# A change to a kernel

A Trainium2 kernel in raw Bass. Each change is traced through the code before it is run; then its result is given, and at the end why.

## The inputs

From the reference program:

~~~python
D_MODEL = 1024
BATCH = 1
SEQ = 1024
DEPTH = 2
GRID_W = 64
CTX_LEN = 256
HEAD_DIM = 64
A_HEADS = (3 * D_MODEL) // (8 * HEAD_DIM)
A_WIDTH = A_HEADS * HEAD_DIM
B_WIDTH = D_MODEL // 4
HYENA_ORDER = 2
C_HEADS = (3 * D_MODEL) // (8 * HEAD_DIM)
C_KV_HEADS = 2
C_WIDTH = C_HEADS * HEAD_DIM
C_KV_WIDTH = C_KV_HEADS * HEAD_DIM
MIX_WIDTH = A_WIDTH + B_WIDTH + C_WIDTH
SPLIT_SIZES = (A_WIDTH, A_WIDTH, A_WIDTH, A_WIDTH, (HYENA_ORDER + 1) * B_WIDTH, B_WIDTH, C_WIDTH, C_KV_WIDTH, C_KV_WIDTH, C_WIDTH)
IN_WIDTH = 4 * A_WIDTH + (HYENA_ORDER + 2) * B_WIDTH + 2 * C_WIDTH + 2 * C_KV_WIDTH
NA_KH = 8
NA_KW = 16
WINDOW = 128
C_BLOCK = 128
ROPE_BASE = 10000.0
HY_EMB = 33
HY_BANDS = (HY_EMB - 1) // 2
HY_FILTER_WIDTH = 64
HY_SHORT = 3
HY_FAST_DECAY = 0.3
HY_SLOW_DECAY = 1.5
HY_TARGET = 1e-2
RMS_EPS = 1e-6
NEG_INF = -1e30
kernel_name = 'hybrid_natten_hyena_swa_prefix_block'
_drawn_inputs = setup_inputs
def setup_inputs(seed: int = 0) -> dict:
    key = jax.random.key(seed)
    ks = jax.random.split(key, 22)
    f32 = jnp.float32
    def nrm(k, shape, s):
        return s * jax.random.normal(k, shape, f32)
    return {
        'x': nrm(ks[0], (BATCH, SEQ, D_MODEL), 1.0),
        'c': nrm(ks[1], (BATCH, D_MODEL), 1.0),
        'ctx': nrm(ks[2], (BATCH, CTX_LEN, D_MODEL), 1.0),
        'c_ctx': nrm(ks[3], (D_MODEL,), 1.0),
        'norm_g': 1.0 + nrm(ks[4], (DEPTH, D_MODEL), 0.02),
        'w_ada': nrm(ks[5], (DEPTH, D_MODEL, 3 * D_MODEL), 0.5 * D_MODEL ** -0.5),
        'b_ada': nrm(ks[6], (DEPTH, 3 * D_MODEL), 0.01),
        'w_in': nrm(ks[7], (DEPTH, D_MODEL, IN_WIDTH), D_MODEL ** -0.5),
        'w_out': nrm(ks[8], (DEPTH, MIX_WIDTH, D_MODEL), MIX_WIDTH ** -0.5),
        'na_rpb': nrm(ks[9], (DEPTH, A_HEADS, 2 * NA_KH - 1, 2 * NA_KW - 1), 0.1),
        'hy_conv_w': nrm(ks[10], (DEPTH, HY_SHORT, (HYENA_ORDER + 1) * B_WIDTH), HY_SHORT ** -0.5),
        'hy_conv_b': nrm(ks[11], (DEPTH, (HYENA_ORDER + 1) * B_WIDTH), 0.01),
        'hy_w1': nrm(ks[12], (DEPTH, HY_EMB, HY_FILTER_WIDTH), 1.0),
        'hy_b1': nrm(ks[13], (DEPTH, HY_FILTER_WIDTH), 0.1),
        'hy_freq1': 1.0 + nrm(ks[14], (DEPTH, HY_FILTER_WIDTH), 0.01),
        'hy_w2': nrm(ks[15], (DEPTH, HY_FILTER_WIDTH, HY_FILTER_WIDTH), HY_FILTER_WIDTH ** -0.5),
        'hy_b2': nrm(ks[16], (DEPTH, HY_FILTER_WIDTH), 0.1),
        'hy_freq2': 1.0 + nrm(ks[17], (DEPTH, HY_FILTER_WIDTH), 0.01),
        'hy_w3': nrm(ks[18], (DEPTH, HY_FILTER_WIDTH, 2 * HYENA_ORDER * B_WIDTH), HY_FILTER_WIDTH ** -0.5),
        'hy_d': nrm(ks[19], (DEPTH, HYENA_ORDER, B_WIDTH), 0.3),
        'sink': nrm(ks[20], (DEPTH, C_HEADS), 1.0),
        'final_g': 1.0 + nrm(ks[21], (D_MODEL,), 0.02),
    }
def setup_inputs(seed=0):
    import zlib
    import numpy as np
    out = dict(_drawn_inputs(seed))
    spreads = {}
    factors = {'ctx': 3.101,
     'norm_g': 4.897,
     'b_ada': 3.219,
     'na_rpb': 53.8,
     'hy_conv_b': 5.076,
     'hy_freq1': 2.859,
     'hy_freq2': 8.0,
     'sink': 8.0,
     'final_g': 7.619}
    for name, (base, spread) in spreads.items():
        noise = np.random.default_rng([zlib.crc32(name.encode()), seed]).standard_normal(out[name].shape)
        drawn = base * np.exp(spread * noise) if base else spread * noise
        out[name] = jnp.asarray(drawn.astype(out[name].dtype))
    for name, factor in factors.items():
        out[name] = (out[name] * factor).astype(out[name].dtype)
    return out
~~~

## The kernel

This version passes the check below. Parts that the changes do not touch are left out, as marked.

~~~python
import math
from contextlib import ExitStack
# ... lines 3 to 9 stand in the diff
D = 1024
KC = D // P
SEQ, CTX = 1024, 256
TOK = SEQ + CTX
NT, NTC = SEQ // P, CTX // P
DEPTH = 2
GRID = 64
CH = 256
HD = 64
QSCALE = HD ** -0.5
EPS = 1e-6
NEG = -1e30
LOWEST = -3.0e38
N_ADA, N_PB, N_Q, N_K, N_V, N_G, N_OUT = 24, 6, 6, 4, 4, 8, 8
RING = 4
N_EARLY = 2 * KC
# ... lines 26 to 43 stand in the diff
assert len(STREAM) % RING == 0 and all(i % 2 == 0 for (_, name, b), i in STREAM_AT.items() if b == 0 and name in ("pb", "out"))
MIX_B, MIX_A, MIX_C = 0, 2, 5
C_HEAD_ORDER = (0, 3, 1, 4, 2, 5)
# ... lines 47 to 66 left out
    pos = np.arange(SEQ)
# ... lines 68 to 80 left out
    cols = np.where(ok, 0, NEG)
    cols = np.concatenate([cols, cols]).astype(np.float32)
# ... lines 83 to 91 left out
def filter_tables(L):
# ... lines 93 to 99 left out
    lo, hi = math.log(1e-2) / 1.5, math.log(1e-2) / 0.3
    deltas = np.abs(np.linspace(lo, hi, CH, dtype=np.float32)).astype(np.float64)
    dec = np.exp(-t.astype(np.float64)[:, None] * deltas[None])
    late = dec[back]
    late[0] = 0.0
    both = np.concatenate([dec, late], 0).reshape(2 * L // P, P, CH)
    return feats, both.transpose(1, 0, 2).astype(np.float32)
def build(nc, A):
    ctx = ExitStack()
# ... lines 109 to 119 stand in the diff
        silu_c = sb("silu_c", [P, KC, 2])
        norm_g = sb("norm_g", [P, DEPTH + 1, KC])
        b_ada = sb("b_ada", [P, DEPTH, N_ADA])
        ada = sb("ada", [P, DEPTH, N_ADA, 2])
# ... lines 124 to 130 stand in the diff
            n = int(np.prod(shape))
            assert start + n <= R_SIZE, (start, shape)
            v = region[:, start:start + n]
            if len(shape) == 2:
# ... lines 135 to 138 left out
        sq = view(9216, 2, TOK)
        sq_sum = view(11776, TOK)
# ... lines 141 to 156 left out
        prod = view(23296, 2, 2, 2 * CH)
        mlp = [view(1024 * i, SEQ) for i in range(3)]
        feats = view(3072, SEQ)
# ... lines 160 to 166 stand in the diff
        t_raw = view(10240, 6, 14, GRID)
        rope_cs = view(10240, 2, SEQ)
        rope_t = view(12288, 2, SEQ)
# ... lines 170 to 174 left out
        q_st = view(24064, 2, 2, P)
        o_sb = view(24576, 2, P)
        m_cols = view(24832, GRID)
# ... lines 178 to 183 stand in the diff
        def sem(name):
            return ctx.enter_context(nc.semaphore(name))
        L2 = range(DEPTH)
# ... lines 187 to 194 stand in the diff
        sq_ready = [sem(f"sq_ready{l}") for l in range(DEPTH + 1)]
        sq_used = [sem(f"sq_used{l}") for l in range(DEPTH + 1)]
        ms_mm, ms_ready, std_ready = sem("ms_mm"), sem("ms_ready"), sem("std_ready")
        ada_ready, scaled, h_ready = sem("ada_ready"), per_layer("scaled"), per_layer("h_ready")
        pads_set, dft_in, pc_ready, conv_ready = sem("pads_set"), per_layer("dft_in"), per_layer("pc_ready"), per_layer("conv_ready")
        tp_ready, tp_taken = per_layer("tp_ready"), per_layer("tp_taken")
        net_in = per_layer("net_in")
        fl_in, dec_in, drow_in = per_layer("fl_in"), per_layer("dec_in"), per_layer("drow_in")
        mlp_mm, arg_ready, hid_ready = per_layer("mlp_mm"), per_layer("arg_ready"), per_layer("hid_ready")
        tap_mm, tap_ready, tsq_ready, tsq_used = (per_layer(x) for x in ("tap_mm", "tap_ready", "tsq_ready", "tsq_used"))
        en_ready, rt_ready = per_layer("en_ready"), per_layer("rt_ready")
# ... lines 206 to 211 stand in the diff
        es_ready, pt_ready, pt_dve, pt_act = sem("es_ready"), sem("pt_ready"), sem("pt_dve"), sem("pt_act")
        o_ready, on_ready, ot_ready, ot_taken = sem("o_ready"), sem("on_ready"), sem("ot_ready"), sem("ot_taken")
        unit_step = sem("unit_step")
        g_mm, g_taken, mix_gated = (per_layer(x) for x in ("g_mm", "g_taken", "mix_gated"))
        g_stored = [[sem(f"g_stored{l}_{b}") for b in range(2)] for l in L2]
        g_in_in = [[sem(f"g_in_in{l}_{b}") for b in range(2)] for l in L2]
        xin_in = [[sem(f"xin_in{l}_{b}") for b in range(2)] for l in L2]
        x_stored, fin_ready = sem("x_stored"), sem("fin_ready")
# ... lines 220 to 232 left out
            def join(self):
                for s, n in self.open.values():
                    self.eng.wait_ge(s, n)
                self.open = {}
        def ntok(l):
            return TOK if l == 0 else SEQ
        def norm_parts(n):
            return [(0, SEQ), (SEQ, TOK)][:1 if n == SEQ else 2]
        def groups(n):
# ... lines 242 to 248 stand in the diff
            return STREAM_AT[l, stage, 0]
        FILLS = [[(2, 2, 3, 0, 3), (0, 2, 3, 0, 3), (0, 1, 1, 1, 2), (0, 1, 1, 1, 2)], [(2, 2, 2, 0, 3), (0, 2, 2, 0, 4)]]
        def time_tiles(l):
# ... lines 252 to 254 left out
        def jobs(l):
            main = [(False, o, NS_MAIN, NT) for o in range(2)]
            return main + ([(True, o, NS_CTX, NTC) for o in range(2)] if l == 0 else [])
        def q_tiles(l):
            near = {0: 0, 1: 0, 6: 4, 7: 4}
# ... lines 260 to 266 stand in the diff
        def sinks_of(tiles, units):
            return sum(tiles[k // 2][0] == "C" for k in range(units))
        before = [(0, 0, 0)]
        for l in L2:
            tiles = q_tiles(l)
            u, c, st = before[-1]
            before.append((u + 6 * len(tiles), c + 3 * sinks_of(tiles, 2 * len(tiles)), st + 3 * steps_of(tiles)))
        def chunks(tile):
            first, n = tile[5:]
            return [(i * P, NT + i) for i in range(NTC)] + [(CTX + i * P, first + i) for i in range(n)]
        block = ctx.enter_context(nc.Block())
        @block.sync
# ... lines 279 to 286 stand in the diff
                for s in range(RING):
                    sp.wait_ge(block_done, i * RING + (s + 1 - RING))
                    sp.dma_start(ring[:, s].rearrange("p k m -> p (k m)"),
                                 A["weights"][bass.ds(i * RING + s, 1)].rearrange("a p f -> (a p) f")
                                 ).then_inc(slot_in[s], 16)
        @block.gpsimd
        def _(pool):
            g = nc.gpsimd
# ... lines 295 to 302 stand in the diff
                pool.dma_start(dst, src).then_inc(consts_in, 16)
            for l in L2:
                if l:
                    pool.wait_ge(block_taken, taken_before(l, "pb"))
                else:
                    pool.wait_ge(early_done, KC)
                pool.dma_start(w12[:], A["w12"][l]).then_inc(net_in[l], 16)
# ... lines 310 to 321 left out
                for ji, (isctx, o, ns, nt) in enumerate(jobs(l)):
# ... lines 323 to 331 left out
                    for s in range(ns):
                        pr_a, pr_b = prod[:, conv_n % 2, 0], prod[:, conv_n % 2, 1]
                        x_n += 1
                        conv_n += 1
                        pool.wait_ge(prod_ready[l], conv_n)
                        pool.wait_ge(x_taken[l], x_n)
# ... lines 338 to 363 stand in the diff
                    pool.dma_start(x_in[:, m % 2], A["x_mid" if l else "x_blocks"][m]).then_inc(xin_in[l][m % 2], 16)
                    if l == 0 and m >= 1:
                        pool.wait_ge(block_taken, taken_before(l, "out") + m)
                        pool.dma_start(A["x_mid"][m - 1], act_t[:, m - 1]).then_inc(x_stored, 16)
                if l == 0:
                    pool.wait_ge(block_taken, taken_before(l, "end"))
                    pool.dma_start(A["x_mid"][KC - 1], act_t[:, KC - 1]).then_inc(x_stored, 16)
# ... lines 371 to 376 left out
        def _(pe):
            mm, tr = nc.tensor.matmul, nc.tensor.transpose
            at = [0]
            def over_blocks(n, emit):
                done = 0
                while done < n:
                    turns, base = (n - done) // RING, at[0] // RING
                    if at[0] % RING == 0 and turns >= 2:
                        with pe.Fori(0, turns) as i:
                            for s in range(RING):
                                pe.wait_ge(slot_in[s], (i + (base + 1)) * 16)
                                emit(i * RING + (done + s), s)
                        done += turns * RING
                        at[0] += turns * RING
                    else:
                        s = at[0] % RING
                        pe.wait_ge(slot_in[s], 16 * (base + 1))
# ... lines 394 to 399 stand in the diff
                    if first_taken or not isinstance(idx, int) or idx >= 2:
                        pe.wait_ge(block_taken, idx + (first_taken - 1))
                    for k in range(KC):
                        if src_ready is not None and (idx == 0 if isinstance(idx, int) else s == 0):
                            pe.wait_ge(src_ready, (k + 1) * per_chunk)
                        for gi, (t, w) in enumerate(groups(n)):
                            last = mm(ps[:, 3 * parity + gi, 0:w], ring[:, s, k], src[:, k, t:t + w],
                                      start=(k == 0), stop=(k == KC - 1))
                    last.then_inc(block_done, 1)
                return emit
# ... lines 410 to 427 left out
            def network(l, layer, isctx, bank, n):
# ... lines 429 to 432 left out
                for gi, (t, w) in enumerate(groups(n)):
                    lhs, rhs = (w12[0:66, 0], feats[0:66, t:t + w]) if layer == 0 else (w12[:, 1], mlp[2][:, t:t + w])
                    last = mm(ps[:, bank + gi, 0:w], lhs, rhs, start=True, stop=True)
                last.then_inc(mlp_mm[l], 1)
            def hyena(l, fill):
                taps = bf = xn = wn = 0
                for ji, (isctx, o, ns, nt) in enumerate(jobs(l)):
                    at_start, at_taps, at_signal, at_slot, at_end = FILLS[l][ji]
# ... lines 441 to 447 stand in the diff
                                network(l, layer, isctx, 2 * layer, nt * P)
                        pe.wait_ge(hid_ready[l], 2 * isctx + 2)
                    if isctx and o == 0:
                        pe.wait_ge(yt_taken[l], 4)
                    for i in range(nt):
                        if taps >= 2:
                            pe.wait_ge(tap_ready[l], taps - 1)
                        for e in range(2):
                            t = 2 * i + e
                            last = mm(ps[:, 4 + taps % 2, e * CH:(e + 1) * CH], hid[:, (t % nt) * P:(t % nt + 1) * P],
# ... lines 458 to 558 left out
                def emit(idx, s):
                    out = ps[:, bank, 2 * idx:2 * idx + 2] if isinstance(idx, int) else ps[:, bank, bass.ds(idx * 2, 2)]
                    for k in range(KC):
                        last = mm(out, ring[:, s, k], silu_c[:, k], start=(k == 0), stop=(k == KC - 1))
                    last.then_inc(block_done, 1)
                return emit
            def with_late(first, count, late_per, ordinal, emit):
                body = RING // math.gcd(RING, 1 + late_per)
                start, each = at[0], 1 + late_per
                def one(i, p):
                    shift = lambda a, n: n if i is None else i * a + n
                    for e in range(each):
                        pos = start + p * each + e
                        s = pos % RING
                        pe.wait_ge(slot_in[s], shift(16 * body * each // RING, 16 * (pos // RING + 1)))
                        if e == 0:
                            emit(shift(body, first + p), s, (first + p) % 2)
                        else:
                            late(shift(body * late_per, ordinal + p * late_per + e - 1), s)
                turns = count // body
                if turns > 1:
                    with pe.Fori(0, turns) as i:
                        for p in range(body):
                            one(i, p)
                for p in range(body * turns if turns > 1 else 0, count):
                    one(None, p)
                at[0] += count * each
            late = ada_block(7)
            def gate_filler(l):
                parts, done = gate_parts(l), [0]
                def fill(n):
                    for _ in range(min(n, len(parts) - done[0])):
# ... lines 591 to 597 left out
                        for k in range(KC):
                            last = mm(ps[:, 6 + c % 2, 0:w], ring[:, s, k], act_t[:, k, t:t + w],
# ... lines 600 to 604 left out
                        else:
                            last.then_inc(g_mm[l], 1)
                return fill
            pe.wait_ge(consts_set, 1)
            pe.wait_ge(silu_ready, 1)
            for l in L2:
# ... lines 611 to 617 stand in the diff
                            for k in range(KC):
                                last = mm(ps[:, 5, col:col + 2], w[:, b, k], silu_c[:, k], start=(k == 0), stop=(k == KC - 1))
                        last.then_inc(early_done, 1)
                sum_of_squares(l, TOK)
                def to_time(b):
                    pe.wait_ge(conv_ready[l], b + 1)
                    for gi, (t0, w) in enumerate(time_tiles(l)):
# ... lines 625 to 627 left out
                        for t in range(t0, t0 + w):
                            col = 1 + t * P + (2 if t >= NT else 0)
                            last = tr(ps[:, 6 + c % 2, (t - t0) * P:(t - t0 + 1) * P], pc_out[:, b % 2, col:col + P], ident[:])
# ... lines 631 to 643 left out
                for b in range(N_PB):
                    s = at[0] % RING
                    pe.wait_ge(slot_in[s], 16 * (at[0] // RING + 1))
                    pb_block(b, s)
                    at[0] += 1
                pe.wait_ge(tp_taken[l], 4 * len(time_tiles(l)))
                fill = gate_filler(l)
# ... lines 651 to 703 stand in the diff
                nu = 2 * len(tiles)
                with act.Fori(0, 3) as pr:
# ... lines 706 to 713 left out
                        if tiles[k // 2][0] == "C":
# ... lines 715 to 731 left out
            def gate_filler(l):
                parts, done = gate_parts(l), [0]
                def fill(n):
                    for _ in range(min(n, len(parts) - done[0])):
# ... lines 736 to 747 left out
                        if l and c == 0:
                            act.wait_ge(mix_gated[0], N_G)
                        act.dma_start(A["gates"][b, :, t:t + w], g_st[:, c % 2, 0:w]).then_inc(g_stored[l][c % 2], 16)
                        done[0] += 1
                return fill
            act.dma_start(condT[:], A["cond"]).then_inc(cond_in, 16)
            act.wait_ge(cond_in, 16)
# ... lines 755 to 761 stand in the diff
                for k in range(KC):
                    for c, (t0, t1) in enumerate(((0, SEQ), (SEQ, TOK))):
                        act.wait_ge(scaled[l], 2 * k + c + 1)
                        fn(act_t[:, k, t0:t1], act_t[:, k, t0:t1], ACT.Identity,
                           bias=ada[:, l, k, c:c + 1]).then_inc(h_ready[l], 1)
                hidden(l, 0, False, SEQ)
                act.wait_ge(pads_set, 6 * (l + 1))
                def pad_block(b):
# ... lines 770 to 772 left out
                    src = ps[:, 3 * (b % 2):3 * (b % 2) + 3].rearrange("p a b -> p (a b)")
# ... lines 774 to 790 left out
                for ji, (isctx, o, ns, nt) in enumerate(jobs(l)):
# ... lines 792 to 810 left out
                    for s in range(ns):
# ... lines 812 to 815 left out
                        wn += 1
                        if s in (2, 5):
# ... lines 818 to 831 stand in the diff
            step = Steps(dve)
            def tt(out, a, op, b, sem=None):
                step(v.tensor_tensor(out, a, b, op), sem)
            def stt(out, a, c, op, b, sem=None):
                step(v.scalar_tensor_tensor(out=out, in0=a, scalar=c, in1=b, op0=ALU.mult, op1=op), sem)
            def mul(out, a, c, sem=None):
                step(v.tensor_scalar(out, a, c, None, ALU.mult), sem)
            add, sub, mult = ALU.add, ALU.subtract, ALU.mult
# ... lines 840 to 981 left out
            def hyena(l):
# ... lines 983 to 985 left out
                for ji, (isctx, o, ns, nt) in enumerate(jobs(l)):
# ... lines 987 to 1060 left out
                    else:
                        step(v.memset(stat_h[:, 0:1], 0.0), yt_ready[l])
                        for gi, (b, t0, w) in enumerate(back_tiles(isctx)):
                            dve.wait_ge(yt_mm[l], back_n + 1)
                            dst = mix[:, b, t0 * P:(t0 + w) * P]
# ... lines 1066 to 1068 left out
                step(v.memset(stat_h[:, 0:1], 0.0), hyena_done[l])
                step.join()
            def take_ada(l, first, n, bank, col):
# ... lines 1072 to 1089 stand in the diff
                nw = len(tiles)
                nu, per = 2 * nw, steps_of(tiles)
                def has_sink(k):
                    return tiles[k // 2][0] == "C"
# ... lines 1094 to 1100 left out
                    def join():
                        dve.wait_ge(unit_step, pr * per + (steps + own[0]))
# ... lines 1103 to 1188 left out
            for l in L2:
# ... lines 1190 to 1209 left out
                for b in range(N_PB):
# ... lines 1211 to 1221 left out
                    else:
                        if l == 0:
                            stt(mix[:, b - 4, SEQ:TOK], x[:, SEQ + 4:SEQ + 4 + CTX], cw[2], add, y[:, SEQ + 3:SEQ + 3 + CTX])
# ... lines 1225 to 1263 stand in the diff
                    src = ps[:, 3 * (m % 2):3 * (m % 2) + 3].rearrange("p a b -> p (a b)")
                    if l == 0:
# ... lines 1266 to 1271 stand in the diff
            norm(DEPTH, SEQ)
            for m in range(KC):
                if m >= 2:
                    dve.wait_ge(fin_out[m % 2], 16 * (m // 2))
                stt(fin[:, m % 2], act_t[:, m, 0:SEQ], norm_g[:, DEPTH, m:m + 1], mult, rstd[:, 0:SEQ], fin_ready)
def lay_out(i):
# ... lines 1278 to 1280 left out
    blocks = lambda w, cols: [w[:, c].reshape(KC, P, P).transpose(1, 0, 2).reshape(P, KC * P) for c in cols]
    rng = lambda a, n: [np.arange(a + P * b, a + P * b + P) for b in range(n)]
    heads = lambda a: [np.concatenate([np.arange(a + HD * h, a + HD * h + HD) for h in C_HEAD_ORDER[p:p + 2]])
# ... lines 1284 to 1290 stand in the diff
            w = i["w_in"][l]
            wv = np.concatenate([w[:, 768:1152], w[:, 3072:3200]], 1).reshape(KC, P, 512).transpose(1, 0, 2)
            per.append(wv[:, 2 * b:2 * b + 2].reshape(P, 1024))
# ... lines 1294 to 1311 left out
    w12 = np.zeros((DEPTH, P, 2, P), f)
# ... lines 1313 to 1331 left out
def kernel(**inputs):
# ... lines 1333 to 1336 left out
    aps = {k: nc.dram_tensor(f"in_{k}", v.shape, F32, kind="ExternalInput").ap() for k, v in arrays.items()}
    aps["x_mid"] = nc.dram_tensor("x_mid", (KC, P, TOK), F32, kind="Internal").ap()
    aps["gates"] = nc.dram_tensor("gates", (N_G, P, TOK), F32, kind="Internal").ap()
    aps["out"] = nc.dram_tensor("out_fm", (KC, P, SEQ), F32, kind="ExternalOutput").ap()
# ... lines 1341 to 1343 left out
~~~

## The check

Each version is built for the chip and then run in the instruction-level simulator with its race detector on. The run must end, and the outputs must be finite and agree with the reference within bounds. A version can fail by a data race, a semaphore race, a deadlock, NaN or inf, wrong values, a read of memory that it has not written, or a refusal by the build. The simulator fills memory that was never written with NaN and refuses most reads of bytes that still belong to an earlier tile.

## Change 1, to the kernel above

~~~diff
--- before.py
+++ after.py
@@ -3,7 +3,7 @@
 import numpy as np
 import concourse.bass as bass
 from concourse import mybir
-F32 = mybir.dt.float32
+F32, F32R = mybir.dt.float32, mybir.dt.float32r
 ALU = mybir.AluOpType
 ACT = mybir.ActivationFunctionType
 P = 128
@@ -26,18 +26,17 @@
 LATE = ([(0, "ada", b) for b in range(N_EARLY, N_ADA)] + [(1, "ada", b) for b in range(N_EARLY)],
         [(1, "ada", b) for b in range(N_EARLY, N_ADA)])
 LATE_PER = (2, 1)
-LATE_FIRST = len(LATE[0]) - LATE_PER[0] * (N_Q + N_K)
+LATE_LAST = len(LATE[0]) - LATE_PER[0] * (N_Q + N_K)
 def stream():
     stage = lambda l, name, n: [(l, name, b) for b in range(n)]
     out = []
     for l in range(DEPTH):
         late = list(LATE[l])
         out += stage(l, "pb", N_PB) + stage(l, "g", N_G)
-        if l == 0:
-            out, late = out + late[:LATE_FIRST], late[LATE_FIRST:]
-        for block in stage(l, "q", N_Q) + stage(l, "k", N_K):
+        out += stage(l, "v", N_V)
+        for block in stage(l, "k", N_K) + stage(l, "q", N_Q):
             out, late = out + [block] + late[:LATE_PER[l]], late[LATE_PER[l]:]
-        out += stage(l, "v", N_V) + stage(l, "out", N_OUT)
+        out += late + stage(l, "out", N_OUT)
     return out
 STREAM = stream()
 STREAM_AT = {block: i for i, block in enumerate(STREAM)}
@@ -109,11 +108,19 @@
     with ctx:
         def sb(name, shape):
             return ctx.enter_context(nc.sbuf_tensor(name, shape, F32))
+        R_SIZE = 26000
+        with ExitStack() as places:
+            def sb_r(name, shape):
+                return places.enter_context(nc.sbuf_tensor(name, shape, F32R))
+            act_r, mix_r, ring_r = sb_r("act_r", [P, KC, TOK]), sb_r("mix_r", [P, KC, TOK]), sb_r("ring_r", [P, RING, KC, P])
+            region_r, w_hi = sb_r("region_r", [P, R_SIZE]), sb_r("w_hi", [P, 2, KC, P])
         act_t = sb("act_t", [P, KC, TOK])
         mix = sb("mix", [P, KC, TOK])
         ring = sb("ring", [P, RING, KC, P])
-        R_SIZE = 26000
         region = sb("region", [P, R_SIZE])
+        g_st = sb("g_st", [P, 2, 512])
+        w12 = sb("w12", [P, 2, P])
+        sb("w_hi_rest", [P, 2 * KC * P - 2 * 512 - 2 * P])
         ident = sb("ident", [P, P])
         ones = sb("ones", [P, P])
         condT = sb("condT", [P, KC, 2])
@@ -124,7 +131,6 @@
         mod_a = sb("mod_a", [P, KC, 2])
         conv_w = sb("conv_w", [P, DEPTH, N_PB, 4])
         f_small = sb("f_small", [P, DEPTH, 4])
-        w12 = sb("w12", [P, 2, P])
         sink = sb("sink", [P, DEPTH, 6])
         ps = ctx.enter_context(nc.psum_tensor("ps", [P, 8, 512], F32))
         def view(start, *shape):
@@ -160,7 +166,6 @@
         early_w = [mix[:].rearrange("p a b -> p (a b)")[:, 2048 * i:2048 * (i + 1)] if i < 5 else
                    view(3072 + 2048 * (i - 5), 2048) for i in range(KC)]
         d_row = view(25600, CH)
-        g_st = sb("g_st", [P, 2, 512])
         room = mix[:, 2:8, :].rearrange("p a b -> p (a b)").rearrange("p (u c) -> p u c", c=CH)
         k_fm = view(0, N_K, TOK)
         v_tm = view(5120, NT + NTC, 512)
@@ -178,6 +183,11 @@
         m_rows = view(24896, 640)
         m_win = view(25536, 3 * P)
         stat = view(25920, 32)
+        v_hi, v_lo = (region_r[:, at:at + N_V * KC * P].rearrange("p (k m) -> p k m", m=512) for at in (0, 10240))
+        h_hi = region_r[:, 15616:15616 + KC * TOK].rearrange("p (k t) -> p k t", t=TOK)
+        def mix_hi(k):
+            at = 18176 + k * TOK if k < 6 else 5120 + (k - 6) * TOK
+            return region_r[:, at:at + TOK]
         g_in = view(15616, 2, TOK)
         x_in = view(0, 2, TOK)
         fin = view(2560, 2, SEQ)
@@ -187,8 +197,8 @@
         def per_layer(name):
             return [sem(f"{name}{l}") for l in L2]
         consts_in, consts_set, cond_in, silu_ready = sem("consts_in"), sem("consts_set"), sem("cond_in"), sem("silu_ready")
-        early_in, early_done = [sem(f"early_in{k}") for k in range(KC)], sem("early_done")
-        x_loaded = [sem(f"x_loaded{k}") for k in range(KC)]
+        early_in, early_done = [sem(f"early_in{b}") for b in range(2)], sem("early_done")
+        x_loaded = [sem(f"x_loaded{b}") for b in range(2)]
         slot_in = [sem(f"slot_in{s}") for s in range(RING)]
         block_done = sem("block_done")
         block_taken = sem("block_taken")
@@ -206,6 +216,9 @@
         bf_ready, x_mm, x_taken, prod_ready = (per_layer(x) for x in ("bf_ready", "x_mm", "x_taken", "prod_ready"))
         y_part, w_mm, w_taken = (per_layer(x) for x in ("y_part", "w_mm", "w_taken"))
         yt_ready, yt_mm, yt_taken, hyena_done = (per_layer(x) for x in ("yt_ready", "yt_mm", "yt_taken", "hyena_done"))
+        hi_made, lo_made = sem("hi_made"), sem("lo_made")
+        v_hi_made, h_hi_made, h_split, mix_hi_made, mix_split = (
+            per_layer(x) for x in ("v_hi_made", "h_hi_made", "h_split", "mix_hi_made", "mix_split"))
         v_mm, v_taken, rope_in, rope_done = (per_layer(x) for x in ("v_mm", "v_taken", "rope_in", "rope_done"))
         masks_in, traw_in, qst_zero = per_layer("masks_in"), per_layer("traw_in"), sem("qst_zero")
         qst_ready, s_ready, neg_ready, p_ready = sem("qst_ready"), sem("s_ready"), sem("neg_ready"), sem("p_ready")
@@ -242,7 +255,10 @@
             return [(t, min(512, n - t)) for t in range(0, n, 512)]
         TAKEN = N_PB + N_Q + N_K + N_OUT
         def taken_before(l, stage):
-            return l * TAKEN + dict(pb=0, q=N_PB, k=N_PB + N_Q, out=TAKEN - N_OUT, end=TAKEN)[stage]
+            return l * TAKEN + dict(pb=0, k=N_PB, q=N_PB + N_K, out=TAKEN - N_OUT, end=TAKEN)[stage]
+        SPLIT = [STREAM_AT[l, name, b] for l in L2 for name, n in (("k", N_K), ("q", N_Q), ("out", N_OUT)) for b in range(n)]
+        def split_before(l, stage):
+            return l * (N_K + N_Q + N_OUT) + (N_K + N_Q if stage == "out" else 0)
         def gate_parts(l):
             return [(b, t, w) for b in range(N_G) for t, w in groups(ntok(l))]
         def done_at(l, stage):
@@ -260,7 +276,7 @@
             a = [(j, near[j], 4) if j in near else (j, j - 2, 5) for j in range(NT)]
             c = [(j, max(j - 1, 0), 2 if j in (0, NT - 1) else 3) for j in range(NT)]
             x = [(NT + j, 0, 0) for j in range(NTC)] if l == 0 else []
-            return [(kind, *where, *tile) for kind, tiles in (("A", a), ("C", c), ("A", x), ("C", x)) for tile in tiles
+            return [(kind, *where, *tile) for kind, tiles in (("A", a), ("A", x), ("C", c), ("C", x)) for tile in tiles
                     for where in [(MIX_A, None, 0) if kind == "A" else (MIX_C, N_K - 1, 384)]]
         def steps_of(tiles):
             return 2 + sum(2 * (2 if n else 1) + (2 if kind == "C" else 1) for kind, _, _, _, _, _, n in tiles)
@@ -279,8 +295,8 @@
         def _(sp):
             for k in range(KC):
                 if k >= 2:
-                    sp.wait_ge(early_in[k - 2], 16)
-                sp.dma_start(early_w[k], A["early"][k]).then_inc(early_in[k], 16)
+                    sp.wait_ge(early_in[k % 2], 16 * (k // 2))
+                sp.dma_start(early_w[k], A["early"][k]).then_inc(early_in[k % 2], 16)
             for s in range(RING):
                 sp.dma_start(ring[:, s].rearrange("p k m -> p (k m)"), A["weights"][s]).then_inc(slot_in[s], 16)
             with sp.Fori(1, len(STREAM) // RING) as i:
@@ -295,8 +311,8 @@
             g.memset(ones[:], 1.0).then_inc(consts_set, 1)
             for k in range(KC):
                 if k >= 2:
-                    pool.wait_ge(x_loaded[k - 2], 16)
-                pool.dma_start(act_t[:, k], A["x_blocks"][k]).then_inc(x_loaded[k], 16)
+                    pool.wait_ge(x_loaded[k % 2], 16 * (k // 2))
+                pool.dma_start(act_t[:, k], A["x_blocks"][k]).then_inc(x_loaded[k % 2], 16)
             for dst, src in ((ident[:], A["ident"]), (norm_g[:], A["norm_g"]),
                              (b_ada[:], A["b_ada"]), (conv_w[:], A["conv_w"]), (f_small[:], A["f_small"]),
                              (sink[:], A["sink"])):
@@ -338,26 +354,39 @@
                         g.tensor_tensor(spec[:, s, 0], pr_a[:, 0:CH], pr_b[:, CH:], ALU.subtract).then_inc(y_part[l], 1)
                         g.tensor_tensor(spec[:, s, 1], pr_a[:, CH:], pr_b[:, 0:CH], ALU.add).then_inc(y_part[l], 1)
                 pool.wait_ge(hyena_done[l], 1)
+                pool.wait_ge(v_taken[l], NT + NTC)
                 pool.dma_start(rope_cs, A["rope"]).then_inc(rope_in[l], 16)
-                for dst, src in ((m_cols, "m_cols"), (m_rows, "m_rows"), (m_win, "m_win")):
-                    pool.dma_start(dst, A[src]).then_inc(masks_in[l], 16)
-                g.memset(q_st.rearrange("p a b c -> p (a b c)"), 0.0).then_inc(qst_zero, 1)
                 pool.wait_ge(rope_done[l], 1)
                 for h in range(6):
                     for par in range(2):
                         pool.dma_start(t_raw[64 * par:64 * par + 64, h].rearrange("p a b -> p (a b)"),
                                        A["rpb"][l, h, :, 1 - par:15 - par].rearrange("p a b -> p (a b)")
                                        ).then_inc(traw_in[l], 16)
+                pool.wait_ge(block_done, STREAM_AT[l, "q", N_Q - 1] + 1)
+                g.memset(q_st.rearrange("p a b c -> p (a b c)"), 0.0).then_inc(qst_zero, 1)
+                for dst, src in ((m_cols, "m_cols"), (m_rows, "m_rows"), (m_win, "m_win")):
+                    pool.dma_start(dst, A[src]).then_inc(masks_in[l], 16)
                 pool.wait_ge(neg_ready, before[l][0] + 4 * len(q_tiles(l)) + 2 * NT)
                 for b in range(2):
                     pool.wait_ge(g_stored[l][b], 16 * (len(gate_parts(l)) // 2))
+                def load_gate(m):
+                    pool.dma_start(g_in[:, m % 2, 0:ntok(l)], A["gates"][m, :, 0:ntok(l)]).then_inc(g_in_in[l][m % 2], 16)
+                load_gate(0)
+                load_gate(1)
+                tiles_before, n_tiles = before[l][0] // 2, len(q_tiles(l))
                 for m in range(N_G):
-                    if m >= 2:
-                        pool.wait_ge(mix_gated[l], m - 1)
-                    pool.dma_start(g_in[:, m % 2, 0:ntok(l)], A["gates"][m, :, 0:ntok(l)]).then_inc(g_in_in[l][m % 2], 16)
+                    if m == 0:
+                        pool.wait_ge(ot_taken, tiles_before + 3 * n_tiles - n_tiles // 2)
+                    if m == N_G - 1:
+                        pool.wait_ge(ot_taken, tiles_before + 3 * n_tiles)
+                    pool.wait_ge(g_in_in[l][m % 2], 16 * (m // 2 + 1))
+                    g.tensor_tensor(mix[:, m, 0:ntok(l)], mix[:, m, 0:ntok(l)], g_in[:, m % 2, 0:ntok(l)],
+                                    ALU.mult).then_inc(mix_gated[l], 1)
+                    if m + 2 < N_G:
+                        pool.wait_ge(mix_gated[l], m + 1)
+                        load_gate(m + 2)
                 if l:
                     pool.wait_ge(x_stored, 16 * KC)
-                pool.wait_ge(mix_gated[l], 1)
                 for m in range(KC):
                     if m >= 2:
                         pool.wait_ge(block_taken, taken_before(l, "out") + m - 1)
@@ -394,6 +423,22 @@
                         emit(done, s)
                         done += 1
                         at[0] += 1
+            def project_split(hi, lo, n, first_taken, first_split, src_ready):
+                def emit(idx, s, parity=None):
+                    parity = s % 2 if parity is None else parity
+                    pe.wait_ge(block_taken, idx + (first_taken - 1))
+                    pe.wait_ge(lo_made, idx + (first_split + 1))
+                    for k in range(KC):
+                        if idx == 0 if isinstance(idx, int) else s == 0:
+                            pe.wait_ge(src_ready, k + 1)
+                        gs = [(ps[:, 3 * parity + gi, 0:w], t, w) for gi, (t, w) in enumerate(groups(n))]
+                        for out, t, w in gs:
+                            mm(out, w_hi[:, parity, k], hi(k)[:, t:t + w], start=(k == 0), stop=False)
+                            mm(out, w_hi[:, parity, k], lo[:, k, t:t + w], start=False, stop=False)
+                        for out, t, w in gs:
+                            last = mm(out, ring_r[:, s, k], hi(k)[:, t:t + w], start=False, stop=(k == KC - 1))
+                    last.then_inc(block_done, 1)
+                return emit
             def project(src, n, first_taken, src_ready=None, per_chunk=1):
                 def emit(idx, s, parity=None):
                     parity = s % 2 if parity is None else parity
@@ -441,7 +486,7 @@
                     fill(at_start)
                     if ji == 0:
                         pe.wait_ge(fl_in[l], 32)
-                        pe.wait_ge(block_taken, taken_before(l, "q"))
+                        pe.wait_ge(block_taken, taken_before(l, "k"))
                     if o == 0:
                         if isctx:
                             for layer in range(2):
@@ -611,7 +656,7 @@
                 n = ntok(l)
                 if l == 0:
                     for part in range(KC):
-                        pe.wait_ge(early_in[part], 16)
+                        pe.wait_ge(early_in[part % 2], 16 * (part // 2 + 1))
                         w = early_w[part].rearrange("p (b k m) -> p b k m", b=2, k=KC)
                         for b in range(2):
                             col = 2 * (2 * part + b)
@@ -651,53 +696,55 @@
                 hyena(l, fill)
                 fill(len(gate_parts(l)))
                 pe.wait_ge(g_taken[l], len(gate_parts(l)))
-                if l == 0:
-                    over_blocks(LATE_FIRST, late)
-                pe.wait_ge(hyena_done[l], 1)
-                q_emit = project(act_t, n, taken_before(l, "q"))
-                if l == 0:
-                    with_late(0, N_Q + N_K, LATE_PER[l], LATE_FIRST, q_emit)
-                else:
-                    with_late(0, N_Q, LATE_PER[l], 0, q_emit)
-                    k_emit = project(act_t, TOK, taken_before(l, "q"))
-                    with_late(N_Q, len(LATE[l]) - N_Q, LATE_PER[l], N_Q, k_emit)
-                    with_late(len(LATE[l]), N_Q + N_K - len(LATE[l]), 0, 0, k_emit)
-                slots = [(at[0] + i) % RING for i in range(N_V)]
-                for i, s in enumerate(slots):
-                    pe.wait_ge(slot_in[s], 16 * ((at[0] + i) // RING + 1))
-                pe.wait_ge(ada_ready, 3 + l)
                 for t in range(NT + NTC):
                     if t >= 2:
                         pe.wait_ge(v_taken[l], t - 1)
                     for k in range(KC):
-                        w = ring[:, slots[k // 2]].rearrange("p k m -> p (k m)")[:, (k % 2) * 512:(k % 2) * 512 + 512]
-                        last = mm(ps[:, 6 + t % 2], act_t[:, k, t * P:(t + 1) * P], w, start=(k == 0), stop=(k == KC - 1))
-                        if t == NT + NTC - 1 and k % 2:
-                            last.then_inc(block_done, 1)
-                    if t < NT + NTC - 1:
-                        last.then_inc(v_mm[l], 1)
+                        if t == 0:
+                            pe.wait_ge(h_split[l], k + 1)
+                            pe.wait_ge(block_done, STREAM_AT[l, "v", k // 2] + 1)
+                        cols = slice(t * P, (t + 1) * P)
+                        out = ps[:, 6 + t % 2]
+                        mm(out, h_hi[:, k, cols], v_hi[:, k], start=(k == 0), stop=False)
+                        mm(out, h_hi[:, k, cols], v_lo[:, k], start=False, stop=False)
+                        last = mm(out, act_r[:, k, cols], v_hi[:, k], start=False, stop=(k == KC - 1))
+                    last.then_inc(v_mm[l], 1)
                 at[0] += N_V
                 pe.wait_ge(v_taken[l], NT + NTC)
+                h = lambda n: project_split(lambda k: h_hi[:, k], act_r, n, taken_before(l, "k"), split_before(l, "k"), h_split[l])
+                if l == 0:
+                    with_late(0, N_K + N_Q, LATE_PER[l], 0, h(n))
+                    over_blocks(LATE_LAST, lambda idx, s: late(len(LATE[0]) - LATE_LAST + idx, s))
+                else:
+                    with_late(0, N_K, LATE_PER[l], 0, h(TOK))
+                    with_late(N_K, len(LATE[l]) - N_K, LATE_PER[l], N_K, h(n))
+                    with_late(len(LATE[l]), N_Q + N_K - len(LATE[l]), 0, 0, h(n))
+                pe.wait_ge(ada_ready, 3 + l)
                 pe.wait_ge(rope_done[l], 1)
                 pe.wait_ge(qst_zero, l + 1)
                 attention(l)
-                over_blocks(N_OUT, project(mix, n, taken_before(l, "out"), mix_gated[l]))
+                over_blocks(N_OUT, project_split(mix_hi, mix_r, n, taken_before(l, "out"), split_before(l, "out"), mix_split[l]))
             sum_of_squares(DEPTH, SEQ)
         @block.scalar
         def _(act):
             fn = nc.scalar.activation
-            def squares(l, n):
-                for k in range(KC):
-                    if l == 0:
-                        act.wait_ge(x_loaded[k], 16)
-                    else:
-                        act.wait_ge(block_taken, taken_before(l - 1, "out") + k + 1)
-                    if k >= 3:
-                        act.wait_ge(sq_used[l], k - 2)
-                    fn(sq[:, k % 2, 0:n] if k else sq_sum[:, 0:n], act_t[:, k, 0:n], ACT.Square).then_inc(sq_ready[l], 1)
+            def square(l, n, k):
+                if l == 0:
+                    act.wait_ge(x_loaded[k % 2], 16 * (k // 2 + 1))
+                else:
+                    act.wait_ge(block_taken, taken_before(l - 1, "out") + k + 1)
+                if k >= 3:
+                    act.wait_ge(sq_used[l], k - 2)
+                fn(sq[:, k % 2, 0:n] if k else sq_sum[:, 0:n], act_t[:, k, 0:n], ACT.Square).then_inc(sq_ready[l], 1)
+            def roots(l, n):
                 for c, (t0, t1) in enumerate(norm_parts(n)):
                     act.wait_ge(ms_ready, 2 * l + c + 1)
                     fn(rstd[:, t0:t1], rstd[:, t0:t1], ACT.Sqrt).then_inc(std_ready, 1)
+            def upper_part(j):
+                act.wait_ge(slot_in[SPLIT[j] % RING], 16 * (SPLIT[j] // RING + 1))
+                if j >= 2:
+                    act.wait_ge(block_done, SPLIT[j - 2] + 1)
+                fn(w_hi[:, j % 2], ring[:, SPLIT[j] % RING], ACT.Copy).then_inc(hi_made, 1)
             def attention(l):
                 tiles = q_tiles(l)
                 base, _, _ = before[l]
@@ -755,7 +802,10 @@
             fn(silu_c[:], condT[:], ACT.Silu).then_inc(silu_ready, 1)
             for l in L2:
                 n = ntok(l)
-                squares(l, TOK)
+                if l == 0:
+                    for k in range(KC):
+                        square(l, TOK, k)
+                roots(l, TOK)
                 if l == 0:
                     act.wait_ge(consts_in, 16 * 6)
                 act.wait_ge(ada_ready, 3 if l else 1)
@@ -818,14 +868,39 @@
                             fill(at_slot)
                     fill(at_end)
                 fill(len(gate_parts(l)))
+                act.wait_ge(hyena_done[l], 1)
+                for k in range(KC):
+                    if k % 2 == 0:
+                        pos = STREAM_AT[l, "v", k // 2]
+                        act.wait_ge(slot_in[pos % RING], 16 * (pos // RING + 1))
+                        fn(v_hi[:, k:k + 2].rearrange("p k m -> p (k m)"), ring[:, pos % RING].rearrange("p k m -> p (k m)"),
+                           ACT.Copy).then_inc(v_hi_made[l], 1)
+                    fn(h_hi[:, k], act_t[:, k], ACT.Copy).then_inc(h_hi_made[l], 1)
+                for b in range(2):
+                    act.wait_ge(g_stored[l][b], 16 * (len(gate_parts(l)) // 2))
+                first = split_before(l, "k")
                 for t in range(NT + NTC):
-                    if t < NT + NTC - 1:
-                        act.wait_ge(v_mm[l], t + 1)
-                    else:
-                        act.wait_ge(block_done, done_at(l, "v") + N_V)
+                    if t == NT:
+                        upper_part(first)
+                        upper_part(first + 1)
+                    act.wait_ge(v_mm[l], t + 1)
                     fn(v_tm[:, t], ps[:, 6 + t % 2], ACT.Copy).then_inc(v_taken[l], 1)
+                for j in range(2, N_K + N_Q):
+                    upper_part(first + j)
                 attention(l)
-            squares(DEPTH, SEQ)
+                first = split_before(l, "out")
+                upper_part(first)
+                upper_part(first + 1)
+                act.wait_ge(ot_taken, before[l + 1][0] // 2)
+                for k in range(KC):
+                    act.wait_ge(mix_gated[l], k + 1)
+                    fn(mix_hi(k)[:, 0:n], mix[:, k, 0:n], ACT.Copy).then_inc(mix_hi_made[l], 1)
+                for j in range(2, N_OUT):
+                    upper_part(first + j)
+                    square(l + 1, n, j - 2)
+                for k in range(N_OUT - 2, KC):
+                    square(l + 1, n, k)
+            roots(DEPTH, SEQ)
         @block.vector
         def _(dve):
             v = nc.vector
@@ -1072,18 +1147,19 @@
                 tt(ada[:, l, first:first + n], ps[:, bank, 2 * col:2 * (col + n)].rearrange("p (a b) -> p a b", b=2), add,
                    b_ada[:, l, first:first + n].unsqueeze(2).broadcast_to([P, n, 2]), ada_ready)
                 step.join()
-            def rope(l):
+            def rope(l, blk, signal=None):
                 dve.wait_ge(rope_in[l], 16)
-                for blk in [mix[:, MIX_C + i, 0:SEQ] for i in range(3)] + [k_fm[:, N_K - 1, 0:SEQ]]:
-                    step(v.stream_shuffle(rope_t[:, 0], blk, [i ^ 16 for i in range(32)]))
-                    step.join()
-                    tt(rope_t[:, 1], rope_t[:, 0], mult, rope_cs[:, 1])
-                    tt(blk, blk, mult, rope_cs[:, 0])
-                    step.join()
-                    tt(blk, blk, add, rope_t[:, 1])
-                    step.join()
-                step(v.memset(stat[:, 31:32], 0.0), rope_done[l])
-                step.join()
+                step(v.stream_shuffle(rope_t[:, 0], blk, [i ^ 16 for i in range(32)]))
+                step.join()
+                tt(rope_t[:, 1], rope_t[:, 0], mult, rope_cs[:, 1])
+                tt(blk, blk, mult, rope_cs[:, 0])
+                step.join()
+                tt(blk, blk, add, rope_t[:, 1], signal)
+                step.join()
+            def lower_part(j):
+                s = SPLIT[j] % RING
+                dve.wait_ge(hi_made, j + 1)
+                v.tensor_tensor(ring_r[:, s], ring[:, s], w_hi[:, j % 2], sub).then_inc(lo_made, 1)
             def attention(l):
                 tiles = q_tiles(l)
                 base, sinks, steps = before[l]
@@ -1225,39 +1301,48 @@
                         stt(mix[:, b - 4, 0:SEQ], x[:, 2:2 + SEQ], cw[2], add, y[:, 1:1 + SEQ], conv_ready[l])
                     step.join()
                 hyena(l)
-                for dst, first, stage, count, width in ((mix, MIX_A, "q", N_Q, n), (k_fm, 0, "k", N_K, TOK)):
-                    at = [STREAM_AT[l, stage, b] for b in range(count)]
-                    apart = at[1] - at[0]
-                    looped = count if at[-1] - at[0] == apart * (count - 1) else 0
-                    def take(i, b):
-                        shift = lambda a, x: x if i is None else i * a + x
-                        dve.wait_ge(block_done, shift(2 * apart, at[b] + 1))
-                        src = ps[:, 3 * (b % 2):3 * (b % 2) + 3].rearrange("p a b -> p (a b)")
-                        to = dst[:, first + b] if i is None else \
-                            dst[:, bass.ds(i * 2 + (first + b), 1)].rearrange("p a b -> p (a b)")
-                        v.tensor_scalar(to[:, 0:width], src[:, 0:width], 1.0, None, mult).then_inc(block_taken, 1)
-                    if looped:
-                        with dve.Fori(0, count // 2) as i:
-                            for b in range(2):
-                                take(i, b)
-                    for b in range(looped, count):
-                        take(None, b)
-                dve.wait_ge(block_done, done_at(l, "v"))
+                dve.wait_ge(block_done, STREAM_AT[l, "v", 0])
+                for k in range(KC):
+                    if k % 2 == 0:
+                        dve.wait_ge(v_hi_made[l], k // 2 + 1)
+                        both = slice(k, k + 2)
+                        v.tensor_tensor(v_lo[:, both].rearrange("p k m -> p (k m)"),
+                                        ring[:, STREAM_AT[l, "v", k // 2] % RING].rearrange("p k m -> p (k m)"),
+                                        v_hi[:, both].rearrange("p k m -> p (k m)"), sub).then_inc(block_done, 1)
+                    dve.wait_ge(h_hi_made[l], k + 1)
+                    tt(act_r[:, k], act_t[:, k], sub, h_hi[:, k], h_split[l])
+                first, blocks = split_before(l, "k"), [("k", b) for b in range(N_K)] + [("q", b) for b in range(N_Q)]
+                lower_part(first)
+                lower_part(first + 1)
+                for j, (stage, b) in enumerate(blocks):
+                    dve.wait_ge(block_done, STREAM_AT[l, stage, b] + 1)
+                    dst = k_fm[:, b] if stage == "k" else mix[:, MIX_C + b if b < 3 else MIX_A + b - 3]
+                    width = TOK if stage == "k" else n
+                    src = ps[:, 3 * (j % 2):3 * (j % 2) + 3].rearrange("p a b -> p (a b)")
+                    v.tensor_scalar(dst[:, 0:width], src[:, 0:width], 1.0, None, mult).then_inc(block_taken, 1)
+                    if j + 2 < len(blocks):
+                        lower_part(first + j + 2)
+                    if (stage, b) == ("k", N_K - 1) or stage == "q" and b < 3:
+                        dve.wait_ge(block_taken, taken_before(l, "k") + j + 1)
+                        rope(l, dst[:, 0:SEQ], rope_done[l] if (stage, b) == ("q", 2) else None)
+                dve.wait_ge(block_done, STREAM_AT[l, "out", 0])
                 if l == 0:
                     take_ada(0, N_EARLY, N_ADA - N_EARLY, 7, 0)
                     take_ada(1, 0, N_EARLY, 7, N_ADA - N_EARLY)
                 else:
                     take_ada(1, N_EARLY, N_ADA - N_EARLY, 7, 0)
                 dve.wait_ge(block_taken, taken_before(l, "out"))
-                rope(l)
                 dve.wait_ge(masks_in[l], 16 * 3)
                 dve.wait_ge(traw_in[l], 16 * 12)
                 dve.wait_ge(qst_zero, l + 1)
                 attention(l)
-                for m in range(N_G):
-                    dve.wait_ge(g_in_in[l][m % 2], 16 * (m // 2 + 1))
-                    tt(mix[:, m, 0:n], mix[:, m, 0:n], mult, g_in[:, m % 2, 0:n], mix_gated[l])
-                step.join()
+                first = split_before(l, "out")
+                lower_part(first)
+                for k in range(KC):
+                    dve.wait_ge(mix_hi_made[l], k + 1)
+                    tt(mix_r[:, k, 0:n], mix[:, k, 0:n], sub, mix_hi(k)[:, 0:n], mix_split[l])
+                    if k == 0:
+                        lower_part(first + 1)
                 for m in range(KC):
                     dve.wait_ge(block_done, done_at(l, "out") + m + 1)
                     dve.wait_ge(xin_in[l][m % 2], 16 * (m // 2 + 1))
@@ -1266,6 +1351,8 @@
                         stt(act_t[:, m, SEQ:TOK], src[:, SEQ:TOK], ada[:, l, 2 * KC + m, 1:2], add, x_in[:, m % 2, SEQ:TOK])
                     v.scalar_tensor_tensor(out=act_t[:, m, 0:SEQ], in0=src[:, 0:SEQ], scalar=ada[:, l, 2 * KC + m, 0:1],
                                            in1=x_in[:, m % 2, 0:SEQ], op0=mult, op1=add).then_inc(block_taken, 1)
+                    if m + 2 < N_OUT:
+                        lower_part(first + m + 2)
                     if m > 1:
                         add_squares(l + 1, n, m - 1)
                 add_squares(l + 1, n, KC - 1)
@@ -1284,7 +1371,7 @@
                        for p in (0, 2, 4)]
     per = []
     rows = np.concatenate(rng(384, 2) + rng(0, 3) + heads(640))
-    columns = {"ada": rng(0, N_ADA), "pb": rng(1536, 6), "q": rng(0, 3) + heads(2560), "k": rng(384, 3) + rng(2944, 1),
+    columns = {"ada": rng(0, N_ADA), "pb": rng(1536, 6), "q": heads(2560) + rng(0, 3), "k": rng(384, 3) + rng(2944, 1),
                "g": rng(2304, 2) + rng(1152, 3) + heads(3200), "out": rng(0, 8)}
     for l, name, b in STREAM:
         if name == "v":
~~~

### Trace

**Step 1. The diff by hunk.**
- Header: adds `F32R`. Stream: order becomes pb, g, v, k, q with late blocks, rest of late, out; `LATE_LAST` replaces `LATE_FIRST`.
- Memory: `act_r, mix_r, ring_r, region_r, w_hi` are placed, released, and overlaid by `act_t, mix, ring, region, g_st, w12, w_hi_rest`. New views `v_hi, v_lo, h_hi, mix_hi`.
- Semaphores: `early_in`, `x_loaded` shrink to two each; `hi_made, lo_made` and five per-layer ones appear.
- Helpers: `taken_before`, `SPLIT`, `split_before`; `q_tiles` order A, A-context, C, C-context.
- Pool: rope, masks and `q_st` memset move; gating of `mix` moves from DVE to Pool.
- PE: `project_split`, new v loop on banks 6 and 7.
- ACT: `square`, `roots`, `upper_part`, hi copies. DVE: `lower_part`, per-block `rope`, lo parts. `lay_out`: q columns reordered.

**Step 2. Space and overlay.** Floats per partition: 10240+10240+4096+26000 = 50576. `g_st` 1024 + `w12` 256 + rest 768 = 2048, which is `w_hi`. The small tensors: 128+128+16+16+24+48+96+16+48+8+12 = 540. Total 53164 floats = 212656 bytes. The Trainium skill's SBUF page gives 224 KiB less 16 KiB of scratch, about 208 KiB = 212992. It fits, narrowly. Both lists use the same sizes in the same order, so the aliases coincide if released space is handed out again from the start, as the code's layout requires.

**Step 3. Stream numbers.** Layer 0: pb 0–5, g 6–13, v 14–17, k/q at 18, 21, …, 45 with two late each to 47, four late 48–51, out 52–59. `LATE[0]` has 8+16 = 24, `LATE_LAST` = 24−20 = 4. Layer 1: pb 60–65, g 66–73, v 74–77, eight pairs 78–93, then 94, 95, out 96–103. 104 is divisible by 4, and the starts 52, 60, 96 are even; the assertion holds.

**Step 4. Two engines increment `block_done`. Can a wait be met by the wrong one?** DVE first does `dve.wait_ge(block_done, STREAM_AT[l, "v", 0])`, 14, so every g block is counted. It then adds 15 to 18 in its own order. PE reaches `pe.wait_ge(block_done, STREAM_AT[l, "v", k // 2] + 1)`, 18 at k=6, before it can finish block 18. The increments form one chain. Layer 1 repeats it at 74 and 78.

**Step 5. v buffers.** `v_hi` 0–4096, `v_tm` 5120–10240, `v_lo` 10240–14336, `h_hi` 15616–25856: disjoint. ACT waits `hyena_done[l]` before any of them is written, and DVE waits `v_hi_made`, so hyena's use of the region is past. `act_r` overwrites `act_t` in place; its last other readers are gates (count 14) and the ACT copy (`h_hi_made`). PE lost its own `hyena_done` wait, but `h_split` carries it. Bank 6 or 7 is rewritten only after `v_taken[l] >= t-1`; gates left them after `g_taken`.

**Step 6. Does `w_hi` trample `g_st` or `w12`?** Its first write is at t = 8, `upper_part(first)`, after the waits on `g_stored` and `hyena_done`. In layer 1 the `w12` load waits `block_taken` 24, meaning every out block of layer 0 is consumed. `g_st` is written after `g_mm` of a later PE matmul. Ordered on both sides.

**Step 7. Split pipeline, layer 0.** `upper_part(0)` needs slot 2 at 80, block 18, loaded once block 14 is done; `upper_part(1)` needs block 21, once 17 is done. DVE has counted both without ACT's v copies, so no cycle forms. PE idx 0 waits `lo_made` 1, idx 1 waits 2. `upper_part(2)` needs block 24, loaded after late block 20, and `block_done` 19. DVE takes block 18, then `lower_part(2)`. In the middle, j=5: upper part of block 39 needs block 35, the late of 33, done. Last: block 45 needs 41, late of 39. The `w_hi` parity is idx%2 and j%2 with firsts 0, 10, 18, 28, all even.
Symbolic `s == 0`: in the `Fori` idx 0 sits in slot 2, so `src_ready` is not waited there. The v loop already waited `h_split` 8, closing it. For out, position 52 or 96 is slot 0, so `mix_split` is waited first.
Layer 1: `with_late` counts 4, 4, 2 cover positions 78–95.

**Step 8. Banks.** k/q use 0–2 and 3–5 by parity; PE waits `idx + (first_taken - 1)`, so block idx−2 is taken. Late uses bank 7 after all v copies. `take_ada` reads bank 7 after `block_done` 52, and PE waits `ada_ready` before attention. No overlap.

**Step 9. Operands.** Every new matmul has both operands F32R, each written through an F32R handle by ACT or DVE; PSUM output stays fp32 within one bank (512, 512, 256). hi·hi + hi·lo + lo·hi drops only lo·lo. The Trainium skill does not state the rounding of an F32R write.

**Step 10. Rope and masks.** The rope DMA into 10240–12288 waits `v_taken` 10, so `v_lo` is read out. `k_fm` overlays `v_hi` and is written after block 18, later than the v matmuls. Each rope waits `block_taken` for its block; q blocks 0–2 are now C heads, matching `lay_out`. `rope_done` rides on the last add after joined steps; `t_raw` ends at 15616, exactly below `h_hi`. Masks and `q_st` lie inside `h_hi`, and Pool waits for the last q block.

**Step 11. Gating on Pool. Could it touch a block that attention still uses?** With n=20, m=0 waits for 3n−10 tiles: all A tiles of the last pair. Then mix 0–6 is final, since the last C pair writes mix 7; m=7 waits all 3n. Layer 1: n=16, half is 8 A tiles. `g_in` loads keep the count of A main units, still first. Reuse of `g_in` waits `mix_gated >= m+1`. The `x_in` loads over `k_fm` follow the full `ot_taken` wait. The attention lines are left out, including which engine raises `ot_taken`.

**Step 12. Out phase.** `mix_hi` (18176–25856 and 5120–7680) avoids `g_in`, `x_in` and `sq` 9216–13056, and is written after all tiles. Could `square` and `lower_part` block each other? DVE at m needs `upper_part(m+2)`; ACT before it does `square(m-1)`, needing block m−1 taken and `sq_used` m−3, which the adds up to DVE iteration m−2 supply. At m=2 it needs `square(1)` only; at m=5 `square(4)` and `sq_used` 2, given by iteration 3. The tail `square(6)`, `square(7)` needs no further lower part. It advances. Squares of layer l+1 have width n, TOK then SEQ, as `add_squares(l + 1, n, …)` uses.

**Step 13. Shrunk semaphores.** Load k waits 16·(k//2) on its parity, so load k−2 has landed first. Counts 16 to 64 cannot mix. The semaphore total is unchanged: 12 removed, 12 added.

**Step 14. Weighing.** No fault survived. The riskiest new access is `w_hi` over `g_st` and `w12`, closed by `act.wait_ge(g_stored[l][b], …)` and `act.wait_ge(hyena_done[l], 1)`. Remaining doubt: the narrow fit, F32R rounding, and attention lines not printed. The forecast is a pass.

Verdict before the run: it passes the check (chance of passing: 77 in 100).

### Result

The version passed the check.

## Why change 1 passed

A near version deadlocked:

~~~text
DeadlockException: Deadlock detected!
simulate(): machine quiescent with 19 timeline(s) still parked — deadlock:
  core 0 I-12035: parked on SemWait { wait: SyncWait { sync_type: semaphore, id: 113, ant_name: Some("block_done"), wait_mode: sem_ge_reg, wait_value: None, wait_reg: Some("SP_tmp_95") }, receive_overhead_ns: 0 }
  core 0 I-1852: parked on SemWait { wait: SyncWait { sync_type: semaphore, id: 202, ant_name: Some("v_taken0"), wait_mode: sem_ge_imm, wait_value: Some(10), wait_reg: None }, receive_overhead_ns: 12 }
[cut]
~~~

From that version to this one:

~~~diff
--- before.py
+++ after.py
@@ -27,5 +27,5 @@
         [(1, "ada", b) for b in range(N_EARLY, N_ADA)])
 LATE_PER = (2, 1)
-LATE_FIRST = len(LATE[0]) - LATE_PER[0] * (N_Q + N_K)
+LATE_LAST = len(LATE[0]) - LATE_PER[0] * (N_Q + N_K)
 def stream():
     stage = lambda l, name, n: [(l, name, b) for b in range(n)]
@@ -35,9 +35,7 @@
         out += stage(l, "pb", N_PB) + stage(l, "g", N_G)
         out += stage(l, "v", N_V)
-        if l == 0:
-            out, late = out + late[:LATE_FIRST], late[LATE_FIRST:]
         for block in stage(l, "k", N_K) + stage(l, "q", N_Q):
             out, late = out + [block] + late[:LATE_PER[l]], late[LATE_PER[l]:]
-        out += stage(l, "out", N_OUT)
+        out += late + stage(l, "out", N_OUT)
     return out
 STREAM = stream()
@@ -714,9 +712,8 @@
                 at[0] += N_V
                 pe.wait_ge(v_taken[l], NT + NTC)
-                if l == 0:
-                    over_blocks(LATE_FIRST, late)
                 h = lambda n: project_split(lambda k: h_hi[:, k], act_r, n, taken_before(l, "k"), split_before(l, "k"), h_split[l])
                 if l == 0:
-                    with_late(0, N_K + N_Q, LATE_PER[l], LATE_FIRST, h(n))
+                    with_late(0, N_K + N_Q, LATE_PER[l], 0, h(n))
+                    over_blocks(LATE_LAST, lambda idx, s: late(len(LATE[0]) - LATE_LAST + idx, s))
                 else:
                     with_late(0, N_K, LATE_PER[l], 0, h(TOK))
~~~

The tightest place is the pair of calls `upper_part(first)` and `upper_part(first + 1)` inside ACT's v-copy loop, at `t == NT`. ACT has copied eight tiles there, while PE goes past v only after `pe.wait_ge(v_taken[l], NT + NTC)`, 10. So the ring slots of the first two split blocks must fill without any PE work after v.

In the passing order layer 0's split blocks 0 and 1 stand at 18 and 21. SP loads them at `block_done` 15 and 18. DVE supplies 15 to 18 with its `v_lo` subtractions, which do not depend on ACT's tile copies. In layer 1 the blocks are 78 and 80, needing 75 and 77 of DVE's 75 to 78.

The near version put four late blocks at 18 to 21, so the first k block stood at 22, in slot 2. Its load needs `block_done` 19, that is late block 18. PE emitted that block after the wait for `v_taken0` 10, and ACT held back copies 8 and 9 for the load. The message shows `block_done` and `v_taken0` >= 10 parked; ACT's own wait is cut, so its place in the cycle is likely, by the code. Moving the late blocks behind q removes it. The rule comes from the code.

The trace in hindsight. Step 7 decided it: it put the first two loads behind blocks 14 and 17 and noted that DVE counts both "without ACT's v copies", the very cycle of the near version.

Step 10 is false in "Masks and q_st lie inside `h_hi`": `m_win` covers 25536 to 25920, and `h_hi` ends at 25856.

The pass settles the narrow fit for the build and the F32R rounding for the simulator's check. On a chip both are not run. Step 11 rested on left-out attention lines for `ot_taken`, and step 12 on the left-out increment of `sq_used`.

To carry over. When an engine prefetches from a shared ring in the middle of a loop that another engine waits to see finished, compute which block must be done before that slot refills, and check that it can be done without the rest of the loop.
